# A change to a kernel

A Trainium2 kernel in Tile. Each change is traced through the code before it is run; then its result is given, and at the end why.

## The inputs

From the reference program:

~~~python
D_MODEL = 1024
BATCH = 1
SEQ = 1024
DEPTH = 2
RNN_WIDTH = 1024
RNN_BLOCKS = 16
RNN_CONV = 4
LRU_C = 8.0
NSA_HEADS = 16
NSA_KV_HEADS = 4
HEAD_DIM = 64
GQA_REP = NSA_HEADS // NSA_KV_HEADS
CMP_BLOCK = 32
CMP_STRIDE = 16
CMP_HIDDEN = 128
SLC_BLOCK = 64
SLC_TOPK = 4
WINDOW = 256
Q_CHUNK = 64
FORCE_BONUS = 1.0e4
ROPE_THETA = 500000.0
ROPE_DIM = HEAD_DIM // 4
SC_WIDTH = D_MODEL
SC_CONV = 3
D_FF = 2816
FFN_CONV = 3
EPS = 1e-6
NEG = -1e30
AB_SPLITS = (RNN_WIDTH, RNN_WIDTH, NSA_HEADS * HEAD_DIM) + (NSA_KV_HEADS * HEAD_DIM,) * 6 + (3 * NSA_HEADS,)
AB_IN = sum(AB_SPLITS)
AB_MIX = RNN_WIDTH + NSA_HEADS * HEAD_DIM
kernel_name = 'hybrid_rglru_nsa_shortconv_trunk'
~~~

The reference program's inputs, by name, type and shape:

~~~text
x: float32 [1, 1024, 1024]
c: float32 [1, 1024]
mod_w: float32 [2, 1024, 6144]
mod_b: float32 [2, 6144]
norm_mix_pre: float32 [2, 1024]
norm_mix_post: float32 [2, 1024]
norm_ffn_pre: float32 [2, 1024]
norm_ffn_post: float32 [2, 1024]
ab_w_in: float32 [1, 1024, 4656]
ab_conv_w: float32 [1, 4, 1024]
ab_conv_b: float32 [1, 1024]
lru_w_r: float32 [1, 16, 64, 64]
lru_b_r: float32 [1, 1024]
lru_w_i: float32 [1, 16, 64, 64]
lru_b_i: float32 [1, 1024]
lru_lam: float32 [1, 1024]
cmp_pe_k: float32 [1, 32, 64]
cmp_pe_v: float32 [1, 32, 64]
cmp_wk1: float32 [1, 2048, 128]
cmp_wk2: float32 [1, 128, 64]
cmp_wv1: float32 [1, 2048, 128]
cmp_wv2: float32 [1, 128, 64]
ab_w_out: float32 [1, 2048, 1024]
sc_w_in: float32 [1, 1024, 3072]
sc_conv_w: float32 [1, 3, 1024]
sc_conv_b: float32 [1, 1024]
sc_w_out: float32 [1, 1024, 1024]
ffn_w_gate: float32 [2, 1024, 2816]
ffn_w_up: float32 [2, 1024, 2816]
ffn_conv_w: float32 [2, 3, 2816]
ffn_conv_b: float32 [2, 2816]
ffn_w_down: float32 [2, 2816, 1024]
~~~

## The kernel

This version passes the check below. Parts that the changes do not touch are left out, as marked.

~~~python
import math
from contextlib import ExitStack
import itertools
import numpy as np
import concourse.bass as bass
import concourse.tile as tile
from concourse import mybir
from concourse._compat import with_exitstack
FT = mybir.dt.float32
FR = mybir.dt.float32r
BF = mybir.dt.bfloat16
AF = mybir.ActivationFunctionType
OP = mybir.AluOpType
# ... lines 14 to 16 left out
T = 1024
D = 1024
NT = 8
# ... lines 20 to 22 left out
FF = 2816
NF = FF // 128
NCMP = 64
NBLK = 16
# ... lines 27 to 29 left out
def _col_layout():
    lay, off = {}, 0
    for name, n in (("c", 8), ("mod_b0", 48), ("mod_b1", 48),
                    ("mix_pre0", 8), ("mix_pre1", 8), ("mix_post0", 8), ("mix_post1", 8),
                    ("ffn_pre0", 8), ("ffn_pre1", 8), ("ffn_post0", 8), ("ffn_post1", 8),
# ... lines 35 to 44 left out
def _unit_order():
    order = []
    def mod(i, *vs):
        return [("mod", i, v, k) for v in vs for k in range(8)]
    for k in range(8):
        order += [("modk", k, h) for h in range(2)]
        order += [("ab", j) for j, after in zip((24, 25, 36), (1, 2, 3)) if after == k]
# ... lines 52 to 56 left out
    for j in range(7):
        ab += [("ab", j + 1), ("lru", j), ("ab", 9 + j)]
    ab += [("lru", 7), ("ab", 30), ("ab", 31)]
    for n, u in enumerate(ab):
        order.append(u)
        if u[0] == "ab" and later and n > 0:
            order.append(later.pop(0))
# ... lines 64 to 78 stand in the diff
        for us in ((8 + 2 * c, 16 + 2 * c), (9 + 2 * c, 17 + 2 * c), (2 * c, 2 * c + 1)):
# ... lines 80 to 91 stand in the diff
    return u[0] in ("mod", "modk", "lru", "fg", "fu", "fd", "sc", "sco")
def _is_mod(u):
    return u[0] == "mod"
class K:
    def __init__(self, ctx, tc, aps, stop_after=None, dbg=None):
        self.ctx, self.tc, self.nc = ctx, tc, tc.nc
        self.aps = aps
        self.stop_after = stop_after
        self.dbg = dbg or {}
    def pool(self, name, bufs=1, **kw):
        return self.tc.tile_pool(name=name, bufs=bufs, reuse_waits="tile", **kw)
# ... lines 103 to 105 left out
    def pool_sub(self, out, a, b):
        self.nc.gpsimd.tensor_tensor(out, a, b, op=OP.subtract)
    def pool_add(self, out, a, b):
        self.nc.gpsimd.tensor_tensor(out, a, b, op=OP.add)
    def w_init(self, ns, nw):
        self.ns, self.nw = ns, nw
        self.w_next = 0
        self.w_st, self.w_hl = {}, {}
        self.w_dma_n = 0
        self.w_done = set()
        self.w_split_n = 0
        self.w_used = set()
# ... lines 118 to 122 left out
        same = [k for k in range(i) if self.w_first(k) == self.w_first(i)]
        n = self.n0 if self.w_first(i) else self.ns
        return len(same) < n or same[-n] in self.w_done
    def w_pump(self, ahead):
        upto = min(len(UNITS), self.w_next + ahead)
        while True:
            moved = False
            while self.w_dma_n < len(UNITS) and self.w_room():
                i = self.w_dma_n
                if self.w_first(i):
                    st = self.p_w0.tile([128, 1024], FT, name="w_st0", bufs=self.n0)
# ... lines 134 to 140 stand in the diff
            while self.w_split_n < upto and self.w_split_n < self.w_dma_n:
                i = self.w_split_n
                if _is_raw(UNITS[i]):
                    self.w_split_n += 1
                    moved = True
                    continue
                prev = [k for k in range(i) if not _is_raw(UNITS[k])]
                if len(prev) >= self.nw and prev[-self.nw] not in self.w_used:
                    break
                hi = self.p_wx.tile([128, 1024], FR, name="w_hi", bufs=self.nw)
                lo = self.p_wx.tile([128, 1024], FR, name="w_lo", bufs=self.nw)
                st = self.w_st.pop(i)
                if UNITS[i] == GATES:
                    h3, s3 = (x.rearrange("p (k n) -> p k n", n=128) for x in (hi, st))
                    self.nc.scalar.copy(h3[:, :, :64], s3[:, :, :64])
                    self.pool_sub(h3[:, :, 64:], s3[:, :, :64], h3[:, :, :64].bitcast(FT))
# ... lines 157 to 161 left out
                self.nc.scalar.copy(hi, st)
                for c in (slice(0, 512), slice(512, 1024)):
                    self.pool_sub(lo[:, c], st[:, c], hi[:, c].bitcast(FT))
# ... lines 165 to 170 left out
    def w_get(self, want, ahead=3):
        i = self.w_next
        assert UNITS[i] == want, (UNITS[i], want)
# ... lines 174 to 176 left out
        if _is_raw(UNITS[i]):
# ... lines 178 to 180 left out
    def w_free(self, i, pump=0):
        if _is_raw(UNITS[i]):
            self.w_done.add(i)
            self.w_st.pop(i)
        else:
            self.w_hl.pop(i)
# ... lines 187 to 189 left out
    def mod_unit(self, i, v, k):
        nc = self.nc
        ui, st = self.w_get(("mod", i, v, k))
        if k == 0:
            self.macc = self.new_macc(v)
            nc.vector.tensor_scalar(self.macc, st, self.cact[:, 0:1], None, op0=OP.mult)
        else:
            nc.vector.scalar_tensor_tensor(self.macc, st, self.cact[:, k:k + 1], self.macc, op0=OP.mult, op1=OP.add)
        self.w_free(ui)
        if k == 7:
            macc = self.macc
            def columns():
                m = self.psbig().rearrange("p a (b n) -> p (a b) n", n=128)
                for j in range(8):
                    nc.tensor.transpose(m[:, j, :], macc[:, j * 128:(j + 1) * 128], self.ident)
                mc = self.modc[:, i, v * 8:v * 8 + 8]
                nc.vector.tensor_reduce(mc, m, axis=AX.X, op=OP.add)
                nc.vector.tensor_tensor(mc, mc, self.col(f"mod_b{i}", v * 8, 8), op=OP.add)
            self.mod_due.append(columns)
    def mods_here(self, limit=99):
        n = 0
        while n < limit and self.w_next < len(UNITS) and _is_mod(UNITS[self.w_next]):
            self.mod_unit(*UNITS[self.w_next][1:])
            n += 1
            if n % 8 == 5 and self.mod_due:
                self.mod_due.pop()()
        if self.mod_due:
            self.mod_due.pop()()
    def mod_col(self, gain, i, v):
        c = self.p_sm.tile([128, 8], FT, name="rowc", bufs=2)
        self.nc.vector.scalar_tensor_tensor(c, self.modc[:, i, v * 8:v * 8 + 8], 1.0, self.col(gain, 0, 8), op0=OP.add, op1=OP.mult)
        return c
    def row(self, out, gain, i, v):
        nc = self.nc
        c = self.mod_col(gain, i, v)
        for h in range(2):
            ps = self.ps1()
            for k in range(4):
                nc.tensor.transpose(ps[:, k * 128:(k + 1) * 128], c[:, 4 * h + k:4 * h + k + 1].to_broadcast([128, 128]), self.ident)
            nc.scalar.copy(out[:, h * 512:(h + 1) * 512], ps)
    def rstd(self, x, junk):
        nc = self.nc
        v = self.p_sm.tile([128, 1], FT, name="rs_v", bufs=8)
        nc.scalar.activation(junk, x, AF.Square, accum_out=v)
        nc.vector.tensor_scalar(v, v, 1.0 / D, EPS, op0=OP.mult, op1=OP.add)
        r = self.p_sm.tile([128, 1], FT, name="rs_r", bufs=8)
        nc.gpsimd.tensor_tensor(r, v, self.mhalf, op=OP.pow)
        return r
    def bnd1(self, tt, rowG, src, dst, x, last=False):
        nc = self.nc
        s = slice(tt * 128, (tt + 1) * 128)
        nc.sync.dma_start(x, src[s, :])
        y = self.y[tt]
        r = self.rstd(y, self.junk())
        nc.vector.tensor_tensor(y, y, rowG, op=OP.mult)
        nc.vector.scalar_tensor_tensor(x, y, r, x, op0=OP.mult, op1=OP.add)
        nc.sync.dma_start(dst[s, :], x)
        if not last:
            r = self.rstd(x, self.junk())
            nc.scalar.activation(y, x, AF.Copy, scale=r)
    def proj(self, w, ps, m=128, halves=(0, 1)):
        hi, lo = w
        n = 0
        for k in range(8):
            for st, mv in ((hi, self.hh), (hi, self.hl), (lo, self.hh)):
                for h in halves:
# ... lines 256 to 278 stand in the diff
        else:
            self.nc.vector.tensor_copy(hi, x)
        if eng == "pool":
            self.pool_sub(lo, x, hi.bitcast(FT))
        else:
            self.nc.vector.tensor_tensor(lo, x, hi.bitcast(FT), op=OP.subtract)
    def y_tile(self, n, name="y"):
        return self.p_y.tile([128, 1024], FT, name=name, tag=f"y{n}")
    def run(self):
        nc, tc, ctx, aps = self.nc, self.tc, self.ctx, self.aps
        self.p_c = ctx.enter_context(tc.tile_pool(name="const", bufs=1))
        self.p_sm = ctx.enter_context(tc.tile_pool(name="small", bufs=2))
        self.p_w = ctx.enter_context(tc.tile_pool(name="w", bufs=4))
        es_wx = ExitStack()
        self.p_wx = es_wx.enter_context(self.pool("wx"))
        self.p_d = ctx.enter_context(tc.tile_pool(name="dram", bufs=1, space=DRAM))
# ... lines 295 to 303 left out
        self.d_x = [self.p_d.tile([T, D], FT, name=f"d_x{i}") for i in range(3)]
        self.d_q = self.p_d.tile([NH, 2, HD, T], FT, name="d_q")
        self.d_k = self.p_d.tile([2, NG, 2, HD, T], FT, name="d_k")
        self.d_v = self.p_d.tile([2, NG, 128, NT * 2 * HD], FT, name="d_v")
        self.d_pg = self.p_d.tile([NG, NT, 128, 4, NCMP], FT, name="d_pg")
        self.d_rn = self.p_d.tile([8, 128, 2, T], FT, name="d_rn")
        self.d_act = [self.p_d.tile([n, 128, T], FT, name=f"d_act{i}") for i, n in enumerate((NF, 8, NF))]
# ... lines 311 to 313 left out
        self.p_y = ctx.enter_context(self.pool("y", side="right"))
        self.y = [self.y_tile(tt) for tt in range(NT)]
# ... lines 316 to 321 left out
        if self.dbg:
            for k, f in self.dbg.items():
                nc.sync.dma_start(aps[k], f(self))
    def mixer_ab_in(self, es, es_kv):
        nc, tc, aps = self.nc, self.tc, self.aps
# ... lines 327 to 329 left out
        self.vcmp = p_ac.tile([128, NG, 2, HD], FR, name="vcmp")
        self.gates = p_ac.tile([128, NT, 48], FT, name="gates")
        self.sel = p_ac.tile([128, NG, NT, NBLK], FT, name="sel")
        self.psbig = lambda: p_ps.tile([128, 2, 512], FT, name="mm")
        self.ps1 = lambda: p_ps.tile([128, 2, 512], FT, name="mm")[:, 0, :]
        h_hi = p_h.tile([128, 8, T], FR, name="hh")
        h_lo = p_h.tile([128, 8, T], FR, name="hl")
# ... lines 337 to 339 left out
        mkbig = lambda p, two: lambda name, dt=FT: p.tile([128, 1024], dt, name=name, bufs=2 if name in two else 1)
        with self.pool("wkA0") as p:
            xs = []
            xt = p.tile([128, 8, T], FT, name="xt")
            self.new_macc = lambda v: self.p_sm.tile([128, D], FT, name="macc", bufs=1)
            self.p_w0, self.n0 = p, 2
            for tt in range(NT):
                xs.append(p.tile([128, D], FT, name="xs", bufs=8))
                nc.sync.dma_start(xs[tt], aps["x"][tt * 128:(tt + 1) * 128, :])
                if tt == 0:
                    nc.sync.dma_start(self.colt, aps["cols"][:, :N_SMALL])
# ... lines 351 to 353 left out
            nc.sync.dma_start(self.win, aps["cols"][:, o:o + 384])
            xps = [self.psbig() for _ in range(3)]
            mps = self.psbig()
            A = p.tile([128, 8], FT, name="A0")
            mb = self.col("mod_b0", 0, 16)
            gain = self.col("mix_pre0", 0, 8)
            opened, ks, mas, wait = {}, [], {}, []
            def x_tile(tt):
# ... lines 362 to 370 left out
                nc.scalar.copy(xt[:, :, tt * 128:(tt + 1) * 128], psf)
            def mod_k(k, h, ui, w):
                st = w.rearrange("p (k n) -> p k n", n=256)
                if h == 0:
                    mas[k] = p.tile([128, 2, 2, 128], FT, name="ma", bufs=2)
# ... lines 376 to 394 left out
                wait.append(k)
            def h_k(k):
                sc, sh = A[:, k:k + 1], self.modc[:, 0, k:k + 1]
                hf = p.tile([128, D], FT, name="xs", bufs=8)
# ... lines 399 to 426 left out
            while UNITS[self.w_next][0] == "modk" or len(opened) < 3:
                while len(wait) > 1:
                    h_k(wait.pop(0))
                next_unit()
            while wait:
                h_k(wait.pop(0))
# ... lines 433 to 475 left out
        def step():
# ... lines 477 to 495 left out
        def kc_unit(b, t):
# ... lines 497 to 503 left out
            if b == 0:
                ui, _, ps = opened[("ab", 24 + t)]
# ... lines 506 to 508 left out
            for s in range(2):
                for o in range(2):
                    src = flat(ps)[64 * s:64 * s + 64, o:]
# ... lines 512 to 516 left out
        def compress(b):
            kc = kcs[b]
            us = [self.w_get(("k1" if b == 0 else "v1", i)) for i in range(2)]
# ... lines 520 to 524 left out
            for lp in range(16):
                hi, lo = us[lp // 8][1]
                mv = [x[:, :, 2 * lp:2 * lp + 1009:16] for x in kc]
# ... lines 528 to 578 left out
        ui, _, ps = opened[GATES]
# ... lines 580 to 631 left out
        def q_cmp(j, qh, ql):
# ... lines 633 to 641 left out
            def trans():
# ... lines 643 to 671 left out
                dst = self.d_pg[g, :, :, 2 * (j % 2):2 * (j % 2) + 2, :].rearrange("t p s n -> p t (s n)")
# ... lines 673 to 676 left out
        def topk(g):
# ... lines 678 to 688 left out
            th = m8[:, :, 3:4].to_broadcast([128, n, NBLK])
# ... lines 690 to 715 left out
        def v_unit(b, t, vt, mk_vx):
            ps = unit(("ab", (30 if b == 0 else 34) + t))
            nc.scalar.copy(vt, flat(ps))
            def v_t():
# ... lines 720 to 723 left out
                src = psf.rearrange("p t (g d) -> p g t d", g=2)
# ... lines 725 to 740 left out
        def conv(j):
            ps = unit(("ab", j))
            X = flat(ps)
# ... lines 744 to 748 left out
            xh, xl = big("t2", FR), big("t3", FR)
# ... lines 750 to 758 left out
        def rnn(j, xc, xh, xl, gg):
# ... lines 760 to 774 left out
            th = big("t7")
# ... lines 776 to 790 left out
        nxt = conv(0), gate(0)
        for j in range(7):
            (x, gg), x1 = nxt, conv(j + 1)
            rnn(j, *x, gg)
            nxt = x1, gate(j + 1)
# ... lines 796 to 806 left out
        self.order = [(g, qt) for g in range(NG) for qt in ((0, 4, 1, 5, 2, 6, 3, 7) if g < NG - 1 else (4,0,5,1,6,2,7,3))]
        self.first = self.unit_load(*self.order[0])
    def load_k(self, g):
        ks = []
# ... lines 811 to 831 left out
    def attention(self, es):
        nc, tc, aps = self.nc, self.tc, self.aps
# ... lines 834 to 842 left out
        mk_of = lambda: p2.tile([128, 2, 128], FT, name="of", bufs=1)
# ... lines 844 to 850 left out
        self.y_has = set()
# ... lines 852 to 859 left out
        def down_half(tt, h, ws, ah, al, s):
            ps = p_dn.tile([128, 512], FT, name="dn")
            n, last = 0, 3 * len(ws) - 1
# ... lines 863 to 873 left out
        def filler(c, ws):
            tts = [qt for _, qt in self.order[8 * c:8 * c + 8]]
            rn_load(c, tts[0])
            for n, tt in enumerate(tts):
# ... lines 878 to 880 left out
                for h in range(2):
                    yield lambda h=h, t=t, tt=tt: down_half(tt, h, ws, t[:, :, 0, :], t[:, :, 1, :], slice(0, 128))
        def score_steps(st):
# ... lines 884 to 889 left out
            ks = KV[g][0]
# ... lines 891 to 893 left out
            for hp in range(2):
                mx = p.tile([128, 2, 4], FT, name="mx", bufs=3)
                sm = p.tile([128, 2, 2], FT, name="sm", bufs=3)
                for hh in range(2):
                    h = 2 * hp + hh
                    P = mk_pb() if qt >= 4 else p.tile([128, 512], FT, name="ps", bufs=4)
                    W = p.tile([128, 384], FT, name="pw", bufs=8)
                    st["P"].append(P)
                    st["W"].append(W)
                    def scores(h=h, hh=hh, P=P, W=W, mx=mx, sm=sm):
                        prev = -3e38
                        for c0 in range(0, nk, 512):
# ... lines 906 to 909 left out
                            acc = mx[:, hh, c0 // 512:c0 // 512 + 1]
# ... lines 911 to 925 left out
                def norm(hp=hp, sm=sm):
                    nc.vector.reciprocal(sm, sm)
                    nc.vector.tensor_tensor(sm, sm, gates[:, qt, 4 * g + 2 * hp:4 * g + 2 * hp + 2, 1:3], op=OP.mult)
                    for hh in range(2):
                        P, W = st["P"][2 * hp + hh], st["W"][2 * hp + hh]
# ... lines 931 to 933 left out
        def pv_steps(st):
# ... lines 935 to 937 left out
            items = [("c", 0)] + [("s", k) for k in range(qt + 1)] + [("w", k) for k in range(w0 // 128, qt + 1)]
            tiles = {}
            O = p_o.tile([128, 4, 128], FT, name="o")
            last = len(items) - 1
            def tr(n):
                kind, k = items[n]
                ps = p_t.tile([128, 4, 128], FT, name="t")
                m = 64 if kind == "c" else 128
                for h in range(4):
                    if kind == "c":
                        src = pg[:, h, :]
                    elif kind == "s":
                        src = st["P"][h][:, k * 128:(k + 1) * 128]
                    else:
                        src = st["W"][h][:, k * 128 - w0:k * 128 - w0 + 128]
# ... lines 953 to 958 left out
                else:
                    lo = p2.tile([128, 4, 128], FR, name="ptl", bufs=3)
                    nc.vector.tensor_tensor(lo, ps, hi.bitcast(FT), op=OP.subtract)
                    tiles[n] = (hi, lo)
            def pv(n):
                kind, k = items[n]
                hi, lo = tiles.pop(n)
                if kind == "c":
                    v = self.vcmp[:, g]
                else:
                    v = vs[0 if kind == "s" else 1][:, k]
                if lo is not None:
                    nc.tensor.matmul(O[:64], v[:, 0, :], lo, start=False, stop=False)
                nc.tensor.matmul(O, v, hi, start=(n == 0), stop=(n == last))
            tr(0)
            yield
            for n in range(len(items)):
                if n + 1 < len(items):
                    tr(n + 1)
                pv(n)
                yield
            ol = mk_ol()
            nc.scalar.copy(ol, O[64:])
# ... lines 982 to 985 left out
            nc.scalar.copy(oc[:, 0], of)
            nc.vector.tensor_tensor(oc[:, 1], of, oc[:, 0].bitcast(FT), op=OP.subtract)
            st["oc"] = oc
            yield
        units = self.order
        wsr, wsa = {}, {}
        fill = {}
        def group_w(g):
            a = [self.w_get(("abo", 2 * g + i), 1) for i in range(2)]
            b = [self.w_get(("abo", 8 + 2 * g + i), 1) for i in range(2)]
# ... lines 996 to 998 left out
        for _ in score_steps_run(score_steps(cur)):
            pass
        for n, (g, qt) in enumerate(units):
# ... lines 1002 to 1006 left out
            nxt = None
            sc = iter(())
            if n + 1 < len(units):
                if units[n + 1][0] != g:
                    load_k(g + 1)
                nxt = unit_load(*units[n + 1])
                sc = score_steps(nxt)
# ... lines 1014 to 1020 left out
            for _ in pvs:
                k += 1
                while done_s < ns and done_s * npv <= k * ns:
                    f = next(sc, None)
# ... lines 1025 to 1027 left out
                while done_f < nf and (done_f + 1) * npv <= (k + 1) * nf:
                    f = next(fill[g], None)
# ... lines 1030 to 1032 left out
            for f in sc:
                f()
            ws = [x[1] for x in wsa[g]]
            oc = cur["oc"]
            for h in range(2):
                down_half(qt, h, ws, oc[:, 0], oc[:, 1], slice(0, 128))
            if g == NG - 1:
                if n % 8 == 0:
                    rowG = self.p_sm.tile([128, D], FT, name="macc", bufs=1)
                    self.row(rowG, "mix_post0", 0, 2)
                    bx = self.p_kv.tile([128, 2, T], FT, name="k0", bufs=2)
                if nxt:
                    self.bnd1(qt, rowG, aps["x"], self.d_x[0], bx[:, n % 2, :])
                else:
                    self.last = (qt, rowG)
            cur = nxt
        for x in wsr[NG - 1] + wsa[NG - 1]:
            self.w_free(x[0])
    def rest(self, es):
        nc, tc, aps = self.nc, self.tc, self.aps
        p_ps = es.enter_context(self.pool("psF", 4, space=PSUM))
        p_x = es.enter_context(self.pool("px"))
        p_h = es.enter_context(self.pool("hF"))
        p_j = es.enter_context(self.pool("junkF"))
        self.psbig = lambda: p_ps.tile([128, 2, 512], FT, name="mm")
# ... lines 1058 to 1065 stand in the diff
        def wsplit(src):
            hi, lo = p_x.tile([128, 512], FR, name="xh", bufs=10), p_x.tile([128, 512], FR, name="xl", bufs=10)
# ... lines 1068 to 1091 stand in the diff
            yield
            wt[u1, "S3"] = wsplit(S3)
            yield
            wt[u1, "S4"] = wsplit(S4)
            yield
# ... lines 1097 to 1119 stand in the diff
        def jobs_upto(n):
            while done[0] < n and next(jobs, None) is not None:
                done[0] += 1
        def job_count(n):
            return sum((2 if m % 2 else 7) * len(us) for m, us in enumerate(phases()[:n]))
        BLK = {b: 2 * n for n, b in enumerate(("B11", "B21", "B22", "T1", "T2", "T3", "T4"))}
        hb = {}
        def new_blocks(names):
            for b in names:
                t = [slot(BLK[b] + e, b).rearrange("p a (b n) -> p (a b) n", n=512) for e in range(2)]
                hb[b] = t
        def bsplit(b, k, x, dve=False):
            hi, lo = hb[b][0][:, k, :], hb[b][1][:, k, :]
            nc.scalar.copy(hi, x)
            if dve:
                nc.vector.tensor_tensor(lo, x, hi.bitcast(FT), op=OP.subtract)
            else:
                self.pool_sub(lo, x, hi.bitcast(FT))
        def trans(ps, th, k):
            for q in range(4):
# ... lines 1140 to 1162 stand in the diff
                affine(x22, ps[:, 1, :], AB, k + 4)
                bsplit("B22", k, x22)
                sub(z3, x22, x12)
                sub(x12, x12, h("B11", 0))
                sub(x12, x12, h("B11", 1))
                bsplit("T1", k, x12)
                sub(z, x22, x12)
                bsplit("T2", k, z)
                bsplit("T3", k, z3)
                sub(x12, h("B21", 0), z)
# ... lines 1173 to 1180 stand in the diff
                next(s.steps)()
                next(s.steps)()
                s.left -= 1
            def early(s):
                s.p1()
                s.p2()
                s.steps = iter((lambda: (s.e1(), s.e2()), s.p6, s.e6, s.p5, s.e5, s.p7, s.e7, s.p3, s.e3, s.p4, lambda: None))
                s.left = 5
            def late(s):
                next(s.steps)()
            def prod(s, bank, w, b, start):
                wh, wl = (x.rearrange("p (k n) -> p k n", n=128) for x in wt.pop((s.u[0], w)))
                bh, bl = hb[b]
                n = 0
                for k in range(4):
                    for st, mv in ((wh, bh), (wh, bl), (wl, bh)):
                        nc.tensor.matmul(s.ps[:, bank, :], st[:, k, :], mv[:, k, :], start=start and n == 0, stop=n == 11,
                                         skip_group_check=True)
                        n += 1
            def p1(s):
                s.ps = self.psbig()
# ... lines 1202 to 1208 stand in the diff
                s.prod(1, "A12", "B21", True)
            def e2(s):
                nc.vector.tensor_tensor(s.G1, s.c, s.G1, op=OP.add)
            def p6(s):
                s.prod(0, "S2", "T2", False)
            def e6(s):
                nc.scalar.copy(s.G2, s.a)
# ... lines 1216 to 1222 stand in the diff
            def e7(s):
                nc.vector.tensor_tensor(s.U, s.a, s.U, op=OP.add)
            def p3(s):
                s.prod(1, "S4", "B22", False)
            def e3(s):
                nc.vector.tensor_tensor(s.G2, s.c, s.G2, op=OP.add)
            def p4(s):
                s.prod(0, "A22", "T4", False)
        def up_phase(ph, ts, post, first, extra):
# ... lines 1232 to 1238 stand in the diff
            first()
            ps[0].late()
            ps[1].late()
            at = base + 4
            for n, p in enumerate(ps):
                while p.left:
                    jobs_upto(min(at + 10, end + 8))
                    p.step()
                    at += 1
                    if n == len(ps) - 1:
# ... lines 1249 to 1267 stand in the diff
                nc.vector.tensor_tensor(a1, a1, p.a, op=OP.mult)
                nc.vector.tensor_tensor(a2, a2, p.U, op=OP.mult)
                nc.sync.dma_start(d[f], acc)
            return post
        def post_sc(d):
            accs = {}
            def post(n, p):
                c, e = divmod(n, 3)
                if e < 2:
# ... lines 1277 to 1283 stand in the diff
                b1, b2 = (b[:, half(h)] for h in p.ts)
                nc.vector.tensor_tensor(b1, b1, p.a, op=OP.mult)
                nc.vector.tensor_tensor(a, a, p.G, op=OP.mult)
                nc.vector.tensor_tensor(b2, b2, p.U, op=OP.mult)
# ... lines 1288 to 1333 stand in the diff
        tmp = [t[:, k, :] for k in range(4)]
        h_first(1, AB, tmp, range(2))
# ... lines 1336 to 1347 stand in the diff
        yield
@with_exitstack
def trunk_kernel(ctx, tc, aps, stop_after=None, dbg=None):
    K(ctx, tc, aps, stop_after, dbg).run()
def _cols_of(v):
    v = np.asarray(v, np.float32)
    return v.reshape(-1, 128).T
def host_arrays(inp):
    f = lambda k: np.asarray(inp[k], np.float32)
    cols = np.zeros((128, NCOL), np.float32)
# ... lines 1358 to 1361 left out
    for i in range(2):
# ... lines 1363 to 1366 left out
        put(f"ffn_cw{i}", np.concatenate([_cols_of(f("ffn_conv_w")[i, k]) for k in range(3)], 1))
        put(f"ffn_cb{i}", _cols_of(f("ffn_conv_b")[i]))
    put("ab_cw", np.concatenate([_cols_of(f("ab_conv_w")[0, k]) for k in range(4)], 1))
# ... lines 1370 to 1375 left out
    put("sc_cw", np.concatenate([_cols_of(f("sc_conv_w")[0, k]) for k in range(3)], 1))
    put("sc_cb", _cols_of(f("sc_conv_b")[0]))
    put("wk2", np.concatenate([f("cmp_wk2")[0]] * 2, 1))
    put("wv2", f("cmp_wv2")[0])
    put("ident", np.eye(128, dtype=np.float32))
    q = np.arange(128)[:, None]
    k = np.arange(384)[None, :] - 256
    put("win", np.where((k <= q) & (k > q - 256), 0.0, NEG))
    t = (np.arange(NT)[None, :, None] * 128 + np.arange(128)[:, None, None])
    n = np.arange(NCMP)[None, None, :]
    put("cmask", np.where(16 * n + 31 <= t, 0.0, NEG).reshape(128, -1))
    b = np.arange(NBLK)[None, None, :]
    tkc = np.where((b == 0) | (b == t // 64), 1.0e4, 0.0) + np.where(b * 64 <= t, 0.0, NEG)
    put("tkc", tkc[:, 2:].reshape(128, -1))
    put("rst", np.broadcast_to(np.where(np.arange(96) % 16 == 0, 0.0, 1.0), (128, 96)))
    j = np.arange(128) % 8
    inv = np.power(np.float32(500000.0), -(j.astype(np.float32)) / np.float32(8)).astype(np.float32)
    ang = (np.arange(T, dtype=np.float32)[None, :] * inv[:, None]).astype(np.float32)
    rope = np.stack([np.cos(ang), np.sin(ang)], 1).astype(np.float32)
    wr, wi = f("lru_w_r")[0], f("lru_w_i")[0]
    lru = np.zeros((8, 128, 256), np.float32)
    for s in range(2):
        r = slice(64 * s, 64 * s + 64)
        lru[:, r, 64 * s:64 * s + 64] = wr[s::2]
        lru[:, r, 128 + 64 * s:192 + 64 * s] = wi[s::2]
# ... lines 1401 to 1419 stand in the diff
            w = mw[0][u[2] * 512:(u[2] + 1) * 512, :2048].reshape(4, 128, 2, 8, 128)[:, :, :, u[1]]
# ... lines 1421 to 1428 stand in the diff
def kernel(**inputs):
    import concourse.bacc as _bacc
    import concourse.tile as _tile
    from concourse.bass_utils import run_bass_kernel_spmd as _run
    nc = _bacc.Bacc("TRN2", target_bir_lowering=False, num_devices=1)
    arrays, aps = {}, {}
    for name, a in host_arrays(inputs).items():
        arrays[f"in_{name}_dram"] = a
        aps[name] = nc.dram_tensor(f"in_{name}_dram", a.shape, mybir.dt.from_np(a.dtype), kind="ExternalInput").ap()
    aps["out"] = nc.dram_tensor("out_0_dram", (T, D), FT, kind="ExternalOutput").ap()
    with _tile.TileContext(nc, schedule_with_timeline_sim=True) as tc:
        trunk_kernel(tc, aps)
    r = _run(nc, [arrays], core_ids=[0])
    return r.results[0]["out_0_dram"].reshape(1, T, D)
~~~

## The check

Each version is built for the chip and then run in the instruction-level simulator with its race detector on. The run must end, and the outputs must be finite and agree with the reference within bounds. A version can fail by a data race, a semaphore race, a deadlock, NaN or inf, wrong values, a read of memory that it has not written, or a refusal by the build. The simulator fills memory that was never written with NaN and refuses most reads of bytes that still belong to an earlier tile. Tile gives a tile its slot at its first write; tiles of one tag take their slots in the order in which the code first writes them, while other ready work may be reordered; a deadlock over slots is found when the kernel is built.

## Change 1, to the kernel above

~~~diff
--- before.py
+++ after.py
@@ -64,15 +64,16 @@
     order.extend(later)
     for g in range(4):
         order += [("abo", 2 * g), ("abo", 2 * g + 1), ("abo", 8 + 2 * g), ("abo", 9 + 2 * g)]
+    def out(kind, n):
+        for th in range(2):
+            order.extend(kind + (dh, fp) for dh in range(2) for fp in range(n // 2))
     def ffn(i, mods):
         for f in range(NF):
             order.extend([("fg", i, f), ("fu", i, f)])
-            if mods and f > 0:
-                order.append(mods.pop(0))
-        for f in range(NF):
-            order.append(("fd", i, f))
-            if mods:
-                order.append(mods.pop(0))
+            for _ in range(2 if f % 8 == 7 else 1):
+                if mods and f > 0:
+                    order.append(mods.pop(0))
+        out(("fd", i), NF)
     ffn(0, mod(0, 5) + mod(1, 1, 0))
     mods = mod(1, 2, 4, 3)
     for c in range(4):
@@ -80,12 +81,12 @@
             order.extend(("sc", u) for u in us)
             if c + us[0] > 8:
                 order.extend(mods.pop(0) for _ in range(2))
-    order.extend(("sco", j) for j in range(4))
     order.extend(mods)
-    order.extend(("sco", j) for j in range(4, 8))
+    out(("sco",), 8)
     ffn(1, mod(1, 5))
     return order
 UNITS = _unit_order()
+UNIT_AT = {u: i for i, u in enumerate(dict.fromkeys(UNITS))}
 GATES = ("ab", 36)
 N_FIRST = 19
 def _is_raw(u):
@@ -134,7 +135,7 @@
                 else:
                     st = self.p_w.tile([128, 1024], FT, name="w_st", bufs=self.ns)
                 n = 256 if UNITS[i][0] == "lru" else 1024
-                self.nc.sync.dma_start(st[:, :n], self.aps["wu"][i][:, :n])
+                self.nc.sync.dma_start(st[:, :n], self.aps["wu"][UNIT_AT[UNITS[i]]][:, :n])
                 self.w_st[i] = st
                 self.w_dma_n += 1
                 moved = True
@@ -256,23 +257,6 @@
                     self.nc.tensor.matmul(ps[:m, h, :], st[:, k, :m], mv[h][:, k, :],
                                           start=(n == 0), stop=(n == 23))
                 n += 1
-    def down(self, tt, ws, acts, ps):
-        n, last = 0, 3 * len(ws) - 1
-        s = slice(tt * 128, (tt + 1) * 128)
-        for a, w in zip(acts, ws):
-            for st, mv in ((0, 0), (0, 1), (1, 0)):
-                for h in range(2):
-                    self.nc.tensor.matmul(ps[:, h, :], a[:, st, s], w[h][mv], start=(n == 0), stop=(n == last))
-                n += 1
-    def y_add(self, tt, ps):
-        nc = self.nc
-        y = self.y[tt]
-        p = ps.rearrange("p a b -> p (a b)")
-        if tt in self.y_has:
-            nc.vector.tensor_tensor(y, p, y, op=OP.add)
-        else:
-            nc.scalar.copy(y, p)
-            self.y_has.add(tt)
     def split(self, hi, lo, x, eng="pool", act=True):
         if act:
             self.nc.scalar.copy(hi, x)
@@ -1058,8 +1042,6 @@
         self.ps1 = lambda: p_ps.tile([128, 2, 512], FT, name="mm")[:, 0, :]
         self.junk = lambda: p_j.tile([128, D], BF, name="junk")
         half = lambda h: slice(512 * h, 512 * h + 512)
-        def w_tile(ph, n, name):
-            return self.y_tile((n + (4 if ph == 0 else 0)) % 8, name)
         def slot(n, name, dt=FR):
             return p_h.tile([128, 2, 1024], dt, name=name, tag=f"s{n}")
         wt = {}
@@ -1068,24 +1050,29 @@
             nc.scalar.copy(hi, src)
             self.pool_sub(lo, src, hi.bitcast(FT))
             return hi, lo
-        def pair_jobs(ph, u1, u2):
+        def pair_jobs(u1, u2, early):
             self.mods_here()
             i1, s1 = self.w_get(u1)
             a11, a12 = s1[:, half(0)], s1[:, half(1)]
             wt[u1, "A11"] = wsplit(a11)
-            yield
-            wt[u1, "A12"] = wsplit(a12)
-            yield
+            if early:
+                yield
+                wt[u1, "A12"] = wsplit(a12)
+                yield
             i2, s2 = self.w_get(u2)
             a21, a22 = s2[:, half(0)], s2[:, half(1)]
-            S12, S34 = w_tile(ph, 0, "S12"), w_tile(ph, 1, "S34")
+            S12, S34 = self.y_tile(6, "S12"), self.y_tile(7, "S34")
             S1, S2, S3, S4 = S12[:, half(0)], S12[:, half(1)], S34[:, half(0)], S34[:, half(1)]
             tt = nc.vector.tensor_tensor
             tt(S1, a21, a22, op=OP.add)
             tt(S2, S1, a11, op=OP.subtract)
-            wt[u1, "S2"] = wsplit(S2)
             tt(S4, a12, S2, op=OP.subtract)
             tt(S3, a11, a21, op=OP.subtract)
+            if not early:
+                yield
+                wt[u1, "A12"] = wsplit(a12)
+                yield
+            wt[u1, "S2"] = wsplit(S2)
             self.w_free(i1, 2)
             yield
             wt[u1, "S1"] = wsplit(S1)
@@ -1097,23 +1084,24 @@
             wt[u1, "A22"] = wsplit(a22)
             self.w_free(i2, 2)
             yield
-        def out_jobs(u):
+        def out_jobs(u, th):
             self.mods_here()
             i, s = self.w_get(u)
-            wt[u, 0] = wsplit(s[:, half(0)])
+            fp = u[-1]
+            wt[u, 2 * fp] = wsplit(s[:, half(0)])
             yield
-            wt[u, 1] = wsplit(s[:, half(1)])
+            wt[u, 2 * fp + 1] = wsplit(s[:, half(1)])
             self.w_free(i, 2)
             yield
         def phases():
             fg = lambda i: [(("fg", i, f), ("fu", i, f)) for f in range(NF)]
             sc = [p for c in range(4) for p in ((8 + 2 * c, 16 + 2 * c), (9 + 2 * c, 17 + 2 * c), (2 * c, 2 * c + 1))]
-            return [fg(0), [("fd", 0, f) for f in range(NF)], [(("sc", a), ("sc", b)) for a, b in sc],
-                    [("sco", j) for j in range(8)], fg(1), [("fd", 1, f) for f in range(NF)]]
+            out = lambda kind, n: [kind + (dh, fp) for _ in range(2) for dh in range(2) for fp in range(n // 2)]
+            return [fg(0), out(("fd", 0), NF), [(("sc", a), ("sc", b)) for a, b in sc], out(("sco",), 8), fg(1), out(("fd", 1), NF)]
         def all_jobs():
             for n, us in enumerate(phases()):
-                for u in us:
-                    for _ in (out_jobs(u) if n % 2 else pair_jobs(n, *u)):
+                for m, u in enumerate(us):
+                    for _ in (out_jobs(u, 0) if n % 2 else pair_jobs(*u, m < 2)):
                         yield n
         jobs = all_jobs()
         done = [0, 0]
@@ -1140,23 +1128,23 @@
                 nc.tensor.transpose(ps[:, q * 128:(q + 1) * 128], self.y[4 * th + q][:, k * 128:(k + 1) * 128], self.ident)
         def affine(out, ps, AB, k):
             nc.vector.tensor_scalar(out, ps, AB[0][:, k:k + 1], AB[1][:, k:k + 1], op0=OP.mult, op1=OP.add)
-        def h_first(th, AB, tmp, ks=range(8)):
+        def h_first(th, AB, tmp=None, ks=range(8)):
             for k in ks:
                 if k % 4 == 0:
                     new_blocks(("B11", "B21")[k // 4:k // 4 + 1])
                 ps = self.ps1()
                 trans(ps, th, k)
-                hf = tmp[k % 4]
+                hf = tmp[k % 4] if tmp else p_x.tile([128, 512], FT, name="hf", tag="xl" if k % 2 else "xh", bufs=10)
                 affine(hf, ps, AB, k)
                 bsplit(("B11", "B21")[k // 4], k % 4, hf, k % 2 == 0)
-        def h_second(ph, th, AB):
+        def h_second(th, AB):
             new_blocks(("B22", "T1", "T2", "T3", "T4"))
             sub, add = (lambda o, a, b: nc.vector.tensor_tensor(o, a, b, op=OP.subtract)), (lambda o, a, b: nc.vector.tensor_tensor(o, a, b, op=OP.add))
             for k in range(4):
                 ps = self.psbig()
                 trans(ps[:, 0, :], th, k)
                 trans(ps[:, 1, :], th, k + 4)
-                X, Z = (w_tile(ph, n + 2 * (k % 2), "hx") for n in range(2))
+                X, Z = (self.y_tile(4 + n + 2 * (k % 2), "hx") for n in range(2))
                 x12, x22, z3, z = X[:, half(0)], X[:, half(1)], Z[:, half(0)], Z[:, half(1)]
                 h = lambda b, e: hb[b][e][:, k, :].bitcast(FT)
                 affine(x12, ps[:, 0, :], AB, k)
@@ -1173,8 +1161,8 @@
                 add(x12, x12, h("B21", 1))
                 bsplit("T4", k, x12, True)
         class Pair:
-            def __init__(s, ph, u, n, ts):
-                s.ph, s.u, s.n, s.ts = ph, u, n, ts
+            def __init__(s, u, n, ts):
+                s.u, s.n, s.ts = u, n, ts
                 s.steps = iter((s.p1, s.e1, s.p2, s.e2, s.p6, s.e6, s.p5, s.e5, s.p7, s.e7, s.p3, s.e3, s.p4, lambda: None))
                 s.left = 7
             def step(s):
@@ -1202,7 +1190,7 @@
                 s.a, s.c = s.ps[:, 0, :], s.ps[:, 1, :]
                 s.prod(0, "A11", "B11", True)
             def e1(s):
-                s.G = w_tile(s.ph, 4 + s.n % 2, "G")
+                s.G = self.y_tile(4 + s.n % 2, "G")
                 s.G1, s.G2 = (s.G[:, half(h)] for h in s.ts)
                 nc.scalar.copy(s.G1, s.a)
             def p2(s):
@@ -1216,7 +1204,7 @@
             def p5(s):
                 s.prod(1, "S1", "T1", True)
             def e5(s):
-                s.U = w_tile(s.ph, 2 + s.n % 2, "U")[:, :512]
+                s.U = self.y_tile(2 + s.n % 2, "U")[:, :512]
                 nc.scalar.copy(s.U, s.c)
             def p7(s):
                 s.prod(0, "S3", "T3", False)
@@ -1232,7 +1220,7 @@
             us = phases()[ph]
             base = job_count(ph)
             end = job_count(ph + 1)
-            ps = [Pair(ph, u, n, ts) for n, u in enumerate(us)]
+            ps = [Pair(u, n, ts) for n, u in enumerate(us)]
             jobs_upto(base + 9)
             ps[0].early()
             ps[1].early()
@@ -1249,19 +1237,26 @@
                         extra(7 - p.left)
                 post(n, p)
         acts = {}
-        def act_load(d, f):
-            t = slot(f % 14, "act")
-            nc.sync.dma_start(t[:, 1, :].bitcast(FT), d[f])
-            nc.scalar.copy(t[:, 0, :], t[:, 1, :].bitcast(FT))
-            self.pool_sub(t[:, 1, :], t[:, 1, :].bitcast(FT), t[:, 0, :].bitcast(FT))
-            acts[f] = t
+        def act_load(d, n, th, fp):
+            at = fp if th == 0 else 4 + (fp + 7) % 10 if n == NF else 4 + fp
+            if at < 14 and fp < 10 or th == 0:
+                t = slot(at, "act")
+                hi, lo = t[:, 0, :], t[:, 1, :]
+            else:
+                hi, lo = (self.p_y.tile([128, 1024], FR, name="act", tag=f"y{6 + e}") for e in range(2))
+            v = lambda x: x.rearrange("p (f t) -> p f t", f=2)
+            nc.sync.dma_start(v(lo.bitcast(FT)), d[2 * fp:2 * fp + 2, :, half(th)].rearrange("f p t -> p f t"))
+            nc.scalar.copy(hi, lo.bitcast(FT))
+            self.pool_sub(lo, lo.bitcast(FT), hi.bitcast(FT))
+            for e in range(2):
+                acts[th, 2 * fp + e] = (v(hi)[:, e, :], v(lo)[:, e, :])
         def conv(acc, G, cw, cb):
             nc.scalar.activation(acc, G, AF.Identity, scale=cw(2), bias=cb)
             for s in (1, 2):
                 nc.vector.scalar_tensor_tensor(acc[:, s:], G[:, :T - s], cw(2 - s), acc[:, s:], op0=OP.mult, op1=OP.add)
         def post_ffn(i, d):
             def post(f, p):
-                acc = w_tile(2 * i * 2, 6 + f % 2, "acc")
+                acc = self.y_tile(f % 2, "acc")
                 conv(acc, p.G, lambda k: self.col(f"ffn_cw{i}", k * NF + f), self.col(f"ffn_cb{i}", f))
                 nc.scalar.activation(acc, acc, AF.Silu)
                 a1, a2 = (acc[:, half(h)] for h in p.ts)
@@ -1277,7 +1272,7 @@
                     j = 2 * c + e
                     nc.vector.tensor_tensor(p.G1, p.G1, p.a, op=OP.mult)
                     nc.vector.tensor_tensor(p.G2, p.G2, p.U, op=OP.mult)
-                    acc = accs[j] = self.y_tile(6 + e, "acc")
+                    acc = accs[j] = self.y_tile(e, "acc")
                     conv(acc, p.G, lambda k: self.col("sc_cw", k * 8 + j), self.col("sc_cb", j))
                     return
                 a, b = accs.pop(2 * c), accs.pop(2 * c + 1)
@@ -1288,46 +1283,79 @@
                 nc.sync.dma_start(d[2 * c], a)
                 nc.sync.dma_start(d[2 * c + 1], b)
             return post
-        def out_phase(ph, d, norm, src, dst, nxt):
+        def out_phase(ph, d, n, norm, src, dst, nxt):
             us = phases()[ph]
             base = job_count(ph)
+            end = job_count(ph + 1)
+            loads = iter([(th, fp) for th in range(2) for fp in range(n // 2)])
+            at = 0
+            def load_upto(th, fp):
+                while (th, fp) not in loaded:
+                    x = next(loads)
+                    if x not in loaded:
+                        act_load(d, n, *x)
+                        loaded.add(x)
+            self.mods_here()
+            rowG = self.p_sm.tile([128, D], FT, name="macc", bufs=1)
+            self.row(rowG, *norm)
+            AB = mods_of(*nxt) if nxt else None
             self.y = [None] * NT
-            self.y_has = set()
-            last = len(us) // 2 - 1
-            for c in range(last + 1):
-                fs = (2 * c, 2 * c + 1)
-                for f in range(2 * c + 6):
-                    if f < len(us) and f not in acts and f >= 2 * c:
-                        act_load(d, f)
-                jobs_upto(min(base + 4 * c + 10, base + 2 * len(us) + (2 if nxt and c == last else 0)))
-                ws = [[wt.pop((us[f], h)) for h in range(2)] for f in fs]
-                if c == last:
-                    self.mods_here()
-                    rowG = self.p_sm.tile([128, D], FT, name="macc", bufs=1)
-                    self.row(rowG, *norm)
-                    if nxt:
-                        AB = mods_of(*nxt)
-                        tmp = [slot(10, "hf", FT).rearrange("p a (b n) -> p (a b) n", n=512)[:, k, :] for k in range(4)]
-                for tt in range(NT):
-                    if c == 0:
-                        self.y[tt] = self.y_tile(tt)
-                    ps = self.psbig()
-                    self.down(tt, ws, [acts[f] for f in fs], ps)
-                    self.y_add(tt, ps)
-                    if c == last:
-                        self.bnd1(tt, rowG, src, dst, slot(12 + tt % 2, "x", FT)[:, 0, :], nxt is None)
-                        if nxt and tt > 4:
-                            h_first(0, AB, tmp, (range(0), range(0, 3), range(3, 8))[tt - 5])
-                for f in fs:
-                    acts.pop(f)
-            return AB if nxt else None
+            between = []
+            def mm(ps, th, dh, f, q, w):
+                for k, (st, mv) in enumerate(((0, 0), (0, 1), (1, 0))):
+                    nc.tensor.matmul(ps[q // 2][:, q % 2, :], acts[th, f][st][:, q * 128:(q + 1) * 128], w[mv],
+                                     start=f == 0 and k == 0, stop=f == n - 1 and k == 2, skip_group_check=True)
+            def keep(ps, th, dh, q):
+                tt = 4 * th + q
+                if dh == 0:
+                    self.y[tt] = self.y_tile(q)
+                nc.scalar.copy(self.y[tt][:, half(dh)], ps[q // 2][:, q % 2, :])
+            def norms(tt):
+                self.bnd1(tt, rowG, src, dst, self.y_tile(4 + tt % 2, "x"), nxt is None)
+            for th in range(2):
+                for dh in range(2):
+                    ps = [self.psbig() for _ in range(2)]
+                    tail = 4 if (th, dh) == (1, 1) else 0
+                    ws = {}
+                    for f in range(n):
+                        for a in range(6):
+                            if (th, f + a) < (1, n):
+                                x = (th, (f + a) // 2) if f + a < n else (th + 1, (f + a - n) // 2)
+                                if x[0] < 2 and (dh == 1 or x[0] == th):
+                                    load_upto(*x)
+                        jobs_upto(min(base + at + 8, end + (2 if nxt else 0)))
+                        u = us[at // 2]
+                        ws[f] = wt.pop((u, f))
+                        at += 1
+                        if f < n - tail:
+                            for q in range(4):
+                                mm(ps, th, dh, f, q, ws[f])
+                            ws.pop(f)
+                        if between and th == 1:
+                            between.pop(0)()
+                    for q in range(4):
+                        for f in sorted(ws):
+                            mm(ps, th, dh, f, q, ws[f])
+                        keep(ps, th, dh, q)
+                        if dh == 1 and th == 1:
+                            while between:
+                                between.pop(0)()
+                            norms(4 + q)
+                    if (th, dh) == (0, 1):
+                        between += [lambda: None] + [lambda tt=tt: norms(tt) for tt in range(4) for _ in range(1)]
+                        if nxt:
+                            between += [lambda k=k: h_first(0, AB, ks=(k,)) for k in range(8)]
+            acts.clear()
+            loaded.clear()
+            return AB
         def mods_of(i, gain, v_sc, v_sh):
             return self.mod_col(gain, i, v_sc), self.modc[:, i, v_sh * 8:v_sh * 8 + 8]
+        loaded = set()
         def acts_ahead(d, n):
             def extra(step):
-                for f in {2: (0, 1), 4: (2, 3)}.get(step, ()):
-                    if f < n - 2:
-                        act_load(d, f)
+                for fp in {2: (0, 1), 4: (2,)}.get(step, ()):
+                    act_load(d, n, 0, fp)
+                    loaded.add((0, fp))
             return extra
         AB = mods_of(0, "ffn_pre0", 4, 3)
         t = slot(6, "hf", FT).rearrange("p a (b n) -> p (a b) n", n=512)
@@ -1336,12 +1364,12 @@
         self.bnd1(*self.last, aps["x"], self.d_x[0], slot(12, "x", FT)[:, 0, :])
         jobs_upto(2)
         h_first(1, AB, tmp, range(2, 8))
-        up_phase(0, (1, 0), post_ffn(0, self.d_act[0]), lambda: h_second(0, 0, AB), acts_ahead(self.d_act[0], NF))
-        AB = out_phase(1, self.d_act[0], ("ffn_post0", 0, 5), self.d_x[0], self.d_x[1], (1, "mix_pre1", 1, 0))
-        up_phase(2, (0, 1), post_sc(self.d_act[1]), lambda: h_second(2, 1, AB), acts_ahead(self.d_act[1], 8))
-        AB = out_phase(3, self.d_act[1], ("mix_post1", 1, 2), self.d_x[1], self.d_x[2], (1, "ffn_pre1", 4, 3))
-        up_phase(4, (0, 1), post_ffn(1, self.d_act[2]), lambda: h_second(4, 1, AB), acts_ahead(self.d_act[2], NF))
-        out_phase(5, self.d_act[2], ("ffn_post1", 1, 5), self.d_x[2], aps["out"], None)
+        up_phase(0, (1, 0), post_ffn(0, self.d_act[0]), lambda: h_second(0, AB), acts_ahead(self.d_act[0], NF))
+        AB = out_phase(1, self.d_act[0], NF, ("ffn_post0", 0, 5), self.d_x[0], self.d_x[1], (1, "mix_pre1", 1, 0))
+        up_phase(2, (0, 1), post_sc(self.d_act[1]), lambda: h_second(1, AB), acts_ahead(self.d_act[1], 8))
+        AB = out_phase(3, self.d_act[1], 8, ("mix_post1", 1, 2), self.d_x[1], self.d_x[2], (1, "ffn_pre1", 4, 3))
+        up_phase(4, (0, 1), post_ffn(1, self.d_act[2]), lambda: h_second(1, AB), acts_ahead(self.d_act[2], NF))
+        out_phase(5, self.d_act[2], NF, ("ffn_post1", 1, 5), self.d_x[2], aps["out"], None)
 def score_steps_run(it):
     for f in it:
         f()
@@ -1401,19 +1429,24 @@
     ab = f("ab_w_in")[0]
     ab = np.concatenate([ab, np.zeros((D, 4736 - ab.shape[1]), np.float32)], 1)
     srcs = {"ab": ab, "sc": f("sc_w_in")[0]}
-    rows = {"abo": f("ab_w_out")[0], "sco": f("sc_w_out")[0]}
+    rows = f("ab_w_out")[0]
     mw, fg, fu, fd = f("mod_w"), f("ffn_w_gate"), f("ffn_w_up"), f("ffn_w_down")
     k1 = {"k1": f("cmp_wk1")[0], "v1": f("cmp_wv1")[0]}
-    wu = np.empty((len(UNITS), 128, 1024), np.float32)
+    wu = np.empty((len(set(UNITS)), 128, 1024), np.float32)
     ktile = lambda w, n: w[:, n * 128:(n + 1) * 128].reshape(8, 128, 128).transpose(1, 0, 2).reshape(128, 1024)
-    for i, u in enumerate(UNITS):
+    for u, i in UNIT_AT.items():
         if u[0] == "lru":
             wu[i] = 0
             wu[i, :, :256] = lru[u[1]]
         elif u[0] in srcs:
             wu[i] = ktile(srcs[u[0]], u[1])
-        elif u[0] in rows:
-            wu[i] = rows[u[0]][u[1] * 128:(u[1] + 1) * 128]
+        elif u[0] == "abo":
+            wu[i] = rows[u[1] * 128:(u[1] + 1) * 128]
+        elif u[0] in ("fd", "sco"):
+            w = fd[u[1]] if u[0] == "fd" else f("sc_w_out")[0]
+            dh, fp = u[-2:]
+            w = w[fp * 256:(fp + 1) * 256, dh * 512:(dh + 1) * 512]
+            wu[i] = w.reshape(2, 128, 512).transpose(1, 0, 2).reshape(128, 1024)
         elif u[0] in k1:
             wu[i] = ktile(k1[u[0]][u[1] * 1024:(u[1] + 1) * 1024], 0)
         elif u[0] == "modk":
@@ -1421,8 +1454,6 @@
             wu[i] = w.transpose(1, 0, 2, 3).reshape(128, 1024)
         elif u[0] == "mod":
             wu[i] = mw[u[1]][u[3] * 128:(u[3] + 1) * 128, u[2] * 1024:(u[2] + 1) * 1024]
-        elif u[0] == "fd":
-            wu[i] = fd[u[1]][u[2] * 128:(u[2] + 1) * 128]
         else:
             wu[i] = ktile((fg if u[0] == "fg" else fu)[u[1]], u[2])
     return {"x": np.ascontiguousarray(f("x")[0]), "cols": cols, "rope": rope, "wu": wu}
~~~

### Trace

Step 1. The diff in order.
- `_unit_order`: new `out()` emits output units as (th, dh, fp). In `ffn`, modulation units are placed only in the gate/up loop, with two at f % 8 == 7. `sco` order changes.
- `UNIT_AT`: maps each distinct unit to a `wu` row; the DMA index follows it.
- `down`, `y_add` and `w_tile` are removed.
- `pair_jobs`: `early` flag; S12/S34 go to tags y6/y7.
- `out_jobs`, `phases`, `all_jobs`: keys are (u, f); output units are repeated for each th.
- `h_first`: may take `hf` from tags xh/xl. `h_second`: hx in y4..y7.
- `Pair`: G in y4/y5, U in y2/y3. Posts: acc in y0/y1.
- `act_load`: half-T pairs in slots s0..s13, or y6/y7.
- `out_phase`: rewritten over (th, dh) with two `mm` tiles, a `between` list and y0..y3.
- `host_arrays`: new packing for fd/sco.

Step 2. Modulation counts. `ffn(0, mod(0, 5) + mod(1, 1, 0))` receives 8 + 16 = 24 units. At f=0 the test `f > 0` fails. Trips f=1..21 pop 21, and f=7 and f=15 pop one more each, which makes 23. The old code popped 21 and then the rest in the fd loop. Now `out(("fd", i), NF)` follows with no extend, so does one remain? Yes: ("mod", 1, 0, 7), the last of the list. `mods = mod(1, 2, 4, 3)` is a fresh list.

Step 3. Consequence. `columns` is queued only under `if k == 7:`, so `modc[:, 1, 0:8]` is not produced by these units. Phase 1 asks for `mods_of(1, "mix_pre1", 1, 0)`, whose shift is that slice, and `affine` reads it as AB[1]. The allocation of `modc` is left out, so an initial fill cannot be seen. Without one this is a read of unwritten memory in the simulator; with one the values are wrong.

Step 4. The other mods. Short conv: the condition holds for 1 unit pair at c=0 and 2 each at c=1..3, so 14 mods go there and 10 through `order.extend(mods)`. `ffn(1, mod(1, 5))` has 8, all popped by f=7. Both are complete.

Step 5. Weight packing. For fd the pair fp gives rows fp*256 to fp*256+255, reshaped (2,128,512) and transposed to (128, 2, 512). `s[:, half(0)]` is then f=2fp and half(1) is f=2fp+1. The key is `wt[u, 2 * fp]` and the read is `wt.pop((u, f))` with `us[at // 2]`. At f=0,1 the unit is fp=0; at f=21 it is fp=10. The keys match. On the second th the same key is rewritten after its pop, since a job runs at most 8 ahead while a full repeat is 2n=16 or 44 jobs away.

Step 6. `pair_jobs`. S3 now precedes the `wsplit(S2)`, but each value goes to its own half, so the arithmetic stands. With `early`, jobs 1 and 2 touch only A11/A12. An out phase stops at `end + 2`, so S12 in y6/y7 is not requested before the acts there finish.

Step 7. Act slots, n=22. th=0 uses s0..s10. For th=1, fp=0,1,2 map to 4+7, 4+8, 4+9 = s11, s12, s13, and these are what the last trips of (0,1) preload (f=21, a=5 gives fp=2). fp=3 goes to s4, asked for at (1,0), after (0,1)'s matmuls. fp=10 goes to y6/y7. B11/B21 take s0..s3, whose th=0 acts have ended. For n=8, th=0 uses s0..s3 and th=1 s4..s7. No overlap that needs a later reader.

Step 8. PSUM. psF has 4 buffers of [128, 2, 512] fp32, 4 KiB each, which fills the 16 KiB. Each (th, dh) holds two tiles, four banks, with one q per bank. `start=f == 0 and k == 0` is the only start in its bank, so no other group's bits are cleared; the Trainium skill's PSUM page gives the zero region as that one bank on the written quadrants.

Step 9. `between` in phase 1. After (0,1) the list has 1 + 4 + 8 = 13 entries. (1,0) runs 22 trips, so all 13 are popped there: nothing, norms(0..3), then h_first k=0..7. After that, `keep` at (1,0) takes `self.y_tile(q)` for tt=4..7 on tags y0..y3, whose old tiles have no reader left. Phase 1 is clean here.

Step 10. `between` in phase 3, n=8, nxt given, so again 13 entries. (1,0) has only 8 trips: the empty entry, norms(0..3), h_first k=0,1,2. Five entries, k=3..7, remain. Then `keep` runs with dh=0: `self.y[tt] = self.y_tile(q)`, followed by `nc.scalar.copy(...)`, the first write of a new tile on y0..y3. The pool "y" has one buffer per tag. The old tiles `self.y[0..3]` are still to be read by `trans(ps, 0, k)` for k=3..7.

Step 11. Can the scheduler hoist those transposes ahead of the copies? Call (1,0)'s psum tiles A and B. They are held until their four `keep` copies finish. (1,1) opens E and F and first writes them at f=0, before the pop that runs h_first k=3. The `mm` order is A, B, the tiles of k=0..2 (released by `affine`), E, F, then k=3's tile. With A, B, E, F live, all 4 buffers are taken. k=3 needs one freed.
 - A is freed by copies into new y0 and y1; B by copies into new y2 and y3.
 - New y0..y3 need the old tiles released, which needs the transposes of k=3..7.
 - E and F are freed only by (1,1)'s keeps, which write into those same new y tiles.
This is a closed cycle. Tags are first written in code order, so k=3 cannot overtake E and F, and no reordering opens it.

Step 12. Remaining places. Phase 5 has `nxt` None, so `between` has 5 entries and 22 trips. In phase 2, `h_second(1, AB)` reads y[4..7] on y0..y3, before G, U and acc; hx on y4..y7 follows released x tiles. `hf` on xh/xl adds one to about 8 outstanding of 10. These close.

Step 13. Weighing. Two faults stand. The dropped ("mod", 1, 0, 7) would show only when the program is simulated. The slot cycle of phase 3 is certain on every schedule and is met while Tile allocates slots, at build. The forecast is a deadlock, with the unproduced `modc` slice behind it.

Verdict before the run: it deadlocks (chance of passing: 2 in 100).

### Result

The version deadlocked.

~~~text
DeadlockException: Deadlock detected!
Tile x_19107 (needed by I-19108, InstDMACopy from kernel.py::242) is waiting for a slot of tag 'y4' of pool 'y' (bufs=1); all of that tag's slots are held by x_19045.
Tile y_18913 (needed by I-18914, InstTensorCopy from kernel.py::1312) is waiting for a slot of tag 'y0' of pool 'y' (bufs=1); all of that tag's slots are held by y_18508.
Tile y_18917 (needed by I-18918, InstTensorCopy from kernel.py::1312) is waiting for a slot of tag 'y2' of pool 'y' (bufs=1); all of that tag's slots are held by y_18512.
Tile x_19138 (needed by I-19139, InstDMACopy from kernel.py::242) is waiting for a slot of tag 'y5' of pool 'y' (bufs=1); all of that tag's slots are held by x_19076.
Tile mm_18941 (needed by I-18942, InstMatmult from kernel.py::1128) is waiting for a slot of tag 'mm' (without tag= or offset=, a tile's tag is its name) of pool 'psF' (bufs=4); all of that tag's slots are held by mm_18670, mm_18671, mm_18921, mm_18922.
Tile w_st_19166 (needed by I-19167, InstDMACopy from kernel.py::138) is waiting for a slot of tag 'w_st' (without tag= or offset=, a tile's tag is its name) of pool 'w' (bufs=3); all of that tag's slots are held by w_st_18802, w_st_18865, w_st_18927.
If the tiles on a line above must be live at the same time, raise bufs= for their tag or give some of them another tag.
  line 1470, in kernel: with _tile.TileContext(nc, schedule_with_timeline_sim=True) as tc:
~~~

## Trying a fix

Steps 10 and 11 found this cycle. In the message mm_18941 waits behind the four held 'mm' tiles, and y_18913 and y_18917 wait for y_18508 and y_18512. The x and w_st lines follow from it. Step 2's dropped ("mod", 1, 0, 7) is the second slip, mended here too.

~~~diff
--- before.py
+++ after.py
@@ -74,4 +74,5 @@
                 if mods and f > 0:
                     order.append(mods.pop(0))
+        order.extend(mods)
         out(("fd", i), NF)
     ffn(0, mod(0, 5) + mod(1, 1, 0))
@@ -1334,4 +1335,7 @@
                         if between and th == 1:
                             between.pop(0)()
+                    if (th, dh) == (1, 0):
+                        while between:
+                            between.pop(0)()
                     for q in range(4):
                         for f in sorted(ws):
~~~

The five leftover h_first calls now come before the (1, 0) keeps, with only two of the four 'mm' tiles held, so the old y0 to y3 tiles get their last reads and the cycle opens. About seven split weights leave room for hf among ten. The 24th modulation unit comes before the fd units, ahead of rowG. Phases 4 and 5 were hidden behind the deadlock, and the values have never been compared; those are the remaining risks. Chance of passing: 77 in 100.

The patched version passed the check.

The run confirms that the patched version builds and passes; it was not run on a chip. The drain before the (1,0) keeps cures the cycle. It gives up interleaving five `h_first` calls of phase 3 with the (1,1) trips. The later `while between:` before `norms(4 + q)` now finds an empty list and could go. No run tested `order.extend(mods)` alone, so the need for it rests on the count.

## Why change 1 failed

By the check's rule a tile takes its slot at its first write, and tiles of one tag are first written in code order. So with one buffer per tag, no reader of an old tile may wait for anything that needs the new tile. Before the change `out_phase` had eight y tiles on eight tags and wrote no second set in the phase, and no `h_first` was deferred.

On a chip. The build stops while the instructions are being ordered, so no program exists and nothing reaches a chip.

The trace in hindsight. The forecast of a deadlock was right, and steps 10 and 11 hold. Step 4 is false: "2 each at c=1..3, so 14 mods go there and 10 through". At c=3, us[0]=6 gives 9 > 8, so three pairs qualify there. The eight pairs carry 16 mods, and 8 are left. The outcome does not depend on it. Step 12's "hx on y4..y7 follows released x tiles" holds for y4 and y5 only: on y6 and y7 the hx tiles follow S12 and S34 of the first pair, which `jobs_upto(base + 9)` writes before `first()`. Steps 2 and 3 named a second fault, the lost ("mod", 1, 0, 7). The patched version does not have it, because `order.extend(mods)` now follows the gate/up loop. Its effect was not run alone, and its form rested on the left-out allocation of `modc`.

To carry over. When readers of old tiles are deferred into a list drained once per trip, count entries against trips for the shortest phase. If some are left when the same single-buffer tags are first written again, check that each can run without anything that waits for the new tiles. Here the leftover readers could not, because they needed a PSUM slot, and all four were held by tiles whose evacuation writes those new tiles.
